# A change to a kernel

A Trainium2 kernel in raw Bass. Each change is traced through the code before it is run; then its result is given, and at the end why.

## The inputs

From the reference program:

~~~python
D_MODEL = 1024
BATCH = 1
SEQ = 256
DEPTH = 2
GRID_W = 64
PLE_DIM = 256
N_EVEN = (DEPTH + 1) // 2
N_ODD = DEPTH // 2
EPS = 1e-6
RWKV_HEADS = 8
RWKV_HEAD_DIM = 64
RWKV_WIDTH = RWKV_HEADS * RWKV_HEAD_DIM
DECAY_RANK = 64
ICLR_RANK = 64
GATE_RANK = 128
RWKV_SHIFT_COLS = 3 * RWKV_WIDTH + DECAY_RANK + ICLR_RANK
RWKV_COLS = RWKV_SHIFT_COLS + GATE_RANK
RWKV_GN_EPS = 64e-5
HYENA_WIDTH = D_MODEL - RWKV_WIDTH
HYENA_COLS = 3 * HYENA_WIDTH
SHORT_CONV = 3
FILTER_EMB = 17
FILTER_HIDDEN = 64
DECAY_MIN = math.log(1e-2) / 1.5
DECAY_MAX = math.log(1e-2) / 0.3
IN_COLS = RWKV_COLS + HYENA_COLS
NA_HEADS = 16
NA_HEAD_DIM = D_MODEL // NA_HEADS
NA_WIN_ROWS_MAX = 8
NA_WIN_COLS = 16
D_FF = 2816
FFN_CONV = 3
CTX_LEN = 256
N_MOD = 9
ROPE_THETA = 10000.0
BLOCK_Q = 128
GQA_HEADS = 6
GQA_KV_HEADS = 2
GQA_HEAD_DIM = 64
GQA_Q = GQA_HEADS * GQA_HEAD_DIM
GQA_KV = GQA_KV_HEADS * GQA_HEAD_DIM
GQA_IN = GQA_Q + 2 * GQA_KV
CONV_DIM = 256
CONV_GROUPS = 4
CONV_WIDTH = 3
def setup_inputs(seed=0):
    out = dict(first_inputs(seed))
    for name, value in second_inputs(seed + 1).items():
        if name != "x":
            out[name + "_2"] = value
    return out
def setup_inputs(seed=0):
    import zlib
    import numpy as np
    out = dict(_drawn_inputs(seed))
    spreads = {}
    factors = {'rwkv_w_up': 4.934,
     'rwkv_a0': 4.645,
     'rwkv_k_k': 8.0,
     'rwkv_k_a': 8.0,
     'rwkv_ln_w': 8.0,
     'rwkv_ln_b': 8.0,
     'hy_f_freq': 3.119,
     'na_norm': 8.0,
     'na_q_g': 8.0,
     'na_k_g': 8.0,
     'na_rpb': 4.855,
     'ffn_norm': 3.578,
     'ffn_conv_b': 3.535,
     'ple_norm': 8.0,
     'ctx_2': 5.774,
     'b_mod_2': 3.608,
     'g_norm_2': 8.0,
     'gqa_g_q_2': 64.0,
     'gqa_g_k_2': 64.0,
     'conv_b_2': 64.0,
     'mla_g_cq_2': 64.0,
     'mla_g_ckv_2': 64.0,
     'mla_w_uq_2': 4.699,
     'mla_g_qn_2': 64.0,
     'mla_g_kn_2': 64.0,
     'mla_g_qr_2': 64.0,
     'mla_g_kr_2': 64.0}
    for name, (base, spread) in spreads.items():
        noise = np.random.default_rng([zlib.crc32(name.encode()), seed]).standard_normal(out[name].shape)
        drawn = base * np.exp(spread * noise) if base else spread * noise
        out[name] = __import__('jax').numpy.asarray(drawn.astype(out[name].dtype))
    for name, factor in factors.items():
        out[name] = (out[name] * factor).astype(out[name].dtype)
    return out
~~~

## The kernel

This version passes the check below. Parts that the changes do not touch are left out, as marked.

~~~python
import math
from collections import namedtuple
import numpy as np
import concourse.bass as bass
from concourse import mybir
F32 = mybir.dt.float32
I32 = mybir.dt.int32
ALU = mybir.AluOpType
ACT = mybir.ActivationFunctionType
AX = mybir.AxisListType
D, L, CTX, DEPTH = 1024, 256, 256, 2
T2 = CTX + L
KT = D // 128
# ... lines 14 to 22 left out
FT = D_FF // 128
PLE = 256
GRID_W, NA_HEADS, NA_KW = 64, 16, 16
RPB_R, RPB_C = 15, 31
# ... lines 27 to 29 left out
MH = 6
MK = NOPE + ROPE
# ... lines 32 to 50 left out
        self.sem = nc.alloc_semaphore(name)
        self.n = self.planned = 0
    def reserve(self, count):
        base, self.planned = self.planned, self.planned + count * self.step
        return lambda i: base + (i + 1) * self.step
    def on(self, instruction):
        instruction.then_inc(self.sem, self.step)
        self.n += self.step
Group = namedtuple("Group", "bank free_at done_at freed_at")
Block = namedtuple("Block", "slot arrived_at reuse_at groups")
def bcast(ap, n):
    return ap.unsqueeze(1).to_broadcast([ap.shape[0], n, ap.shape[1]])
def area(t, at, *shape):
    n = int(np.prod(shape))
    assert at + n <= t.shape[1], (at, n, t.shape)
    v = t[:, at:at + n]
    if len(shape) == 2:
        v = v.rearrange("p (a b) -> p a b", a=shape[0])
    elif len(shape) == 3:
        v = v.rearrange("p (a b c) -> p a b c", a=shape[0], b=shape[1])
    elif len(shape) == 4:
        v = v.rearrange("p (a b c d) -> p a b c d", a=shape[0], b=shape[1], c=shape[2])
    return v
def build(nc, ins, out):
    te, ve, ac, gp, sp = nc.tensor, nc.vector, nc.scalar, nc.gpsimd, nc.sync
    signals = []
    def signal(name, step=1):
        signals.append(Signal(nc, name, step))
        return signals[-1]
    acc = [nc.alloc_psum_tensor(f"acc{b}", [128, 512], F32) for b in range(4)]
    aux = [nc.alloc_psum_tensor(f"aux{b}", [128, 512], F32) for b in range(4)]
    slots = [nc.alloc_sbuf_tensor(f"weights{s}", [128, SLOT], F32) for s in range(RING)]
    x = nc.alloc_sbuf_tensor("sb_x", [128, KT, T2], F32)
    xn = nc.alloc_sbuf_tensor("sb_xn", [128, KT * T2], F32)
    big = nc.alloc_sbuf_tensor("sb_big", [128, FT * T2], F32)
    work = nc.alloc_sbuf_tensor("sb_work", [128, 12800], F32)
    col = nc.alloc_sbuf_tensor("sb_cols", [128, NCOL], F32)
    mod = nc.alloc_sbuf_tensor("sb_mod", [128, DEPTH * 72, 2], F32)
    ident = nc.alloc_sbuf_tensor("sb_ident", [128, 128], F32)
    ones = nc.alloc_sbuf_tensor("sb_ones", [128, 128], F32)
    blk64 = nc.alloc_sbuf_tensor("sb_blk64", [128, 128], F32)
    headm = nc.alloc_sbuf_tensor("sb_headm", [128, 320], F32)
    rope = nc.alloc_sbuf_tensor("sb_rope", [128, 4, T2], F32)
# ... lines 94 to 100 left out
    def mm(o, lhsT, rhs, start=True, stop=True):
        return te.matmul(o, lhsT, rhs, start=start, stop=stop, skip_group_check=True)
# ... lines 103 to 105 left out
    msk_in, rpb_in = signal("masks_arrived", 16), signal("rpb_arrived", 16)
# ... lines 107 to 110 left out
    acc_free = [signal(f"acc_free{b}") for b in range(4)]
    ones_set, eps_set = signal("ones_set"), signal("eps_set")
    v_step, a_step = signal("vector_step"), signal("scalar_step")
    last_done, n_groups = [], [0]
    def block(groups, loads=1, banks=(0, 1, 2, 3)):
# ... lines 116 to 118 left out
        for _ in range(groups):
# ... lines 120 to 133 left out
        for dst, src in pairs:
            weights_in[blk.slot].on(sp.dma_start(dst, src))
    def tensor_group(g, rows, ready=None):
        if g.free_at:
            te.wait_ge(acc_free[g.bank].sem, g.free_at)
        for n, (lhsT, rhs) in enumerate(rows):
            if ready is not None:
                sig, value = ready(n)
                te.wait_ge(sig.sem, value)
# ... lines 143 to 150 left out
    def sync_wide(plan, w, kt=KT):
        wv = w.rearrange("(k p) n -> p k n", p=128)
        for blk, at, n in plan:
# ... lines 154 to 182 left out
        W = T2 - N.t0
# ... lines 184 to 193 left out
    def scalar_norm(N):
        W = T2 - N.t0
# ... lines 196 to 204 left out
        ac.wait_ge(a_step.sem, a_step.n)
        rstd_set.on(ac.activation(rstd, rstd, ACT.Exp, scale=-0.5))
# ... lines 207 to 225 left out
    def tensor_wide(plan, rhs, ready):
        for blk, at, n in plan:
            te.wait_ge(weights_in[blk.slot].sem, blk.arrived_at)
            t = k_tiles(blk.slot, 0, KT, n)
            for i, g in enumerate(blk.groups):
                c = 128 * i
                tensor_group(g, [(t(k, c, min(c + 128, n)), rhs(k)) for k in range(KT)],
                             ready if at == 0 and i == 0 else None)
# ... lines 234 to 337 left out
    def scalar_filter(i):
# ... lines 339 to 341 left out
        elif i == 11:
            ac.wait_ge(filt_ss.sem, filt_ss_at(0))
            a_step.on(ac.activation(f_rn, f_rn, ACT.Ln, bias=eps_col))
            ac.wait_ge(a_step.sem, a_step.n)
# ... lines 346 to 348 left out
        for blk, at, n in mix_in:
# ... lines 350 to 413 left out
    def vector_hyena():
        last = mix_groups[-1]
        ve.wait_ge(acc_free[last.bank].sem, last.freed_at)
# ... lines 417 to 462 left out
    def scalar_gate_input():
        ac.wait_ge(filt_ready.sem, filt_ready_at(3))
        g = mix_groups[13]
        ac.wait_ge(acc_free[g.bank].sem, g.freed_at)
# ... lines 467 to 613 left out
    def scalar_prepare(p):
# ... lines 615 to 617 left out
        a_step.on(ac.activation(dm, t1, ACT.Exp, scale=-DECAY_C))
        a_step.on(ac.activation(di, t0, ACT.Exp, scale=DECAY_C))
        a_step.on(ac.activation(dd_next, t0, ACT.Exp, scale=-DECAY_C))
        ac.wait_ge(pd_key.sem, pd_key_at(p))
        ac.wait_ge(a_step.sem, a_step.n)
        a_step.on(ac.activation(kk, k_, ACT.Copy, scale=cols("k_k", 1, p)))
        pd_kksq.on(ac.activation(t0, k_, ACT.Square, scale=cols("k_k", 1, p)))
# ... lines 625 to 628 left out
        ac.wait_ge(a_step.sem, a_step.n)
        pd_unit.on(ac.activation(t1, t1, ACT.Exp, scale=-0.5))
# ... lines 631 to 714 left out
    def tensor_scan(p, other, ahead):
# ... lines 716 to 718 left out
        for src, at, sig in ((kk, 0, sc_bk), (k_, 2, sc_mk)):
# ... lines 720 to 728 left out
        for n, (src, bank) in enumerate(((v_, b0), (None, b1), (kk, aux[0]), (k_, aux[1]))):
# ... lines 730 to 740 left out
        for u, hp, g, tt in UNITS:
# ... lines 742 to 777 left out
        for _ in ahead:
# ... lines 779 to 784 left out
        for u, hp, g, tt in UNITS:
# ... lines 786 to 840 left out
        for c in range(1, 4):
            tt, par = divmod(c, 2)
            for g in range(2):
                for hp in range(2):
                    w = 64 * (2 * g + tt)
                    st = gd_[half(hp), g, 0, :] if c == 1 else st_next[half(hp), c - 2, g, :]
# ... lines 847 to 872 left out
        for _ in ahead:
# ... lines 874 to 886 left out
        for sig, prod, dst, at in ((sc_nn, sc_bk_at(p), nn, 0), (sc_mn, sc_mk_at(p), mn, 2)):
# ... lines 888 to 917 left out
        for _ in ahead:
# ... lines 919 to 950 left out
        for _ in tensor_prepare(0):
# ... lines 952 to 959 left out
        for _ in scalar_prepare(0):
# ... lines 961 to 967 left out
        for _ in vector_prepare(0):
# ... lines 969 to 972 left out
    def gpsimd_rope():
        gp.wait_ge(sc_out.sem, sc_out_at(NP - 1))
        g = mod_blocks[-1][2].groups[0]
        gp.wait_ge(acc_free[g.bank].sem, g.freed_at)
# ... lines 977 to 981 left out
        s.reserve(CT) for s in (gn_sum, gn_cent, gn_sq, gn_var, gn_rstd, ya_ready))
# ... lines 983 to 1014 left out
    def scalar_group_norm():
# ... lines 1016 to 1018 left out
        for ct in range(CT):
            ac.wait_ge(gn_var.sem, gn_var_at(ct))
            a_step.on(ac.activation(gn_rs[:, ct, :], aux[ct][:, L:2 * L], ACT.Ln, scale=1.0 / HD, bias=gn_eps))
            ac.wait_ge(a_step.sem, a_step.n)
# ... lines 1023 to 1070 left out
    def scalar_conv_ffn(F):
        scalar_norm(F.norm)
        for n, g in enumerate(F.groups):
# ... lines 1074 to 1078 left out
            mid_tap.on(ac.activation(u, acc[g.bank][:, 0:L], ACT.Identity, scale=cols("ffn_cw", 1, 132 * F.i + 44 + t),
                                     bias=cols("ffn_cb", 1, 44 * F.i + t)))
            if half == 0:
                ac.wait_ge(acc_free[g.bank].sem, g.freed_at)
                gelu_set.on(ac.activation(u, u, ACT.Gelu_apprx_tanh))
    def vector_conv_ffn(F):
        vector_norm(F.norm)
        for n, g in enumerate(F.groups):
# ... lines 1087 to 1092 left out
            if half:
                ve.wait_ge(acc_free[g.bank].sem, g.freed_at)
# ... lines 1095 to 1116 left out
    def tensor_ple(E):
        te.wait_ge(p_in.sem, E.p)
        te.wait_ge(weights_in[E.proj.slot].sem, E.proj.arrived_at)
# ... lines 1120 to 1134 left out
    def vector_ple(E):
        vector_norm(E.norm)
        for n, g in enumerate(flat(E.gate)):
            sg = ple_sg[:, n % 4, :]
            ve.wait_ge(acc_free[g.bank].sem, g.freed_at)
# ... lines 1140 to 1144 left out
    class Heads:
# ... lines 1146 to 1151 left out
        def done(self, i):
            if self.turn_no[i] is None:
                return hn_scaled, self.at[3](i)
            return hn_done, self.rot[2](self.turn_no[i])
    def head_views(Hn, i):
        raw = Hn.items[i][0]
        s, dk, W = i % 2, raw.shape[0], raw.shape[1]
# ... lines 1159 to 1162 left out
    def tensor_heads(Hn, i):
        for j, what in each(Hn, i):
            raw, sq, rs, ps, dk, W = head_views(Hn, j)
            _, a, _, blk, rot, _ = Hn.items[j]
            if what == "norm":
                te.wait_ge(hn_sq.sem, Hn.at[0](j))
                if j >= 2:
                    sig, value = Hn.done(j - 2)
                    te.wait_ge(sig.sem, value)
# ... lines 1172 to 1175 left out
    def vector_heads(Hn, i):
        for j, what in each(Hn, i):
            raw, sq, rs, ps, dk, W = head_views(Hn, j)
            _, a, gain, _, rot, ready = Hn.items[j]
            if what == "square":
                ve.wait_ge(ready[0].sem, ready[1])
                if j >= 2:
                    sig, value = Hn.done(j - 2)
                    ve.wait_ge(sig.sem, value)
# ... lines 1185 to 1195 left out
    def scalar_heads(Hn, i):
        for j, what in each(Hn, i):
            raw, sq, rs, ps, dk, W = head_views(Hn, j)
            a = Hn.items[j][1]
            if what == "norm":
# ... lines 1201 to 1203 left out
                a_step.on(ac.activation(rs[:, a:W], ps[:, a:], ACT.Ln, scale=1.0 / HD, bias=eps_col[0:dk]))
                ac.wait_ge(a_step.sem, a_step.n)
                hn_rstd.on(ac.activation(rs[:, a:W], rs[:, a:W], ACT.Exp, scale=-0.5))
    def gpsimd_heads(Hn):
        for j in range(len(Hn.items)):
            if Hn.turn_no[j] is not None:
# ... lines 1210 to 1223 stand in the diff
        def __init__(self, x_ready):
            self.norm = Norm(CTX, xv_l, lambda k, h: cols("na_norm", 1, k), x_ready)
            self.qk = wide_plan(2 * D)
            groups = flat(self.qk)
            self.heads = Heads([(na_qk[:, n, :], 0, na_qs if n < 8 else cols("na_k_g"), blk64[:], None,
                                 (acc_free[g.bank], g.freed_at)) for n, g in enumerate(groups)], na_sq, na_rs)
# ... lines 1230 to 1238 stand in the diff
        w = ins["na_w_qkv"][0]
        sync_wide(N.qk, w[:, 0:2 * D])
        wv = w[:, 2 * D:3 * D].rearrange("(k p) n -> p k n", p=128)
        for b, blk in enumerate(N.v):
            sync_load(blk, [(slots[blk.slot][:, :].rearrange("p (k n) -> p k n", k=KT), wv[:, :, 512 * b:512 * b + 512])])
        sync_wide(N.proj, ins["na_w_out"][0])
    def gpsimd_neighbours(N):
        for sig, value in N.norm.x_ready:
            gp.wait_ge(sig.sem, value)
        rp = ins["na_rpb"][0]
        for ip in range(2):
            for h in range(NA_HEADS):
                src = bass.AP(rp.tensor, h * RPB_R * RPB_C + (5 - ip) * RPB_C + 15 - (GRID_W - 1),
# ... lines 1252 to 1254 left out
    def tensor_neighbours(N):
        tensor_norm(N.norm)
        n = 0
        for blk, at, width in N.qk:
            te.wait_ge(weights_in[blk.slot].sem, blk.arrived_at)
            t = k_tiles(blk.slot, 0, KT, width)
            for i, g in enumerate(blk.groups):
                tensor_group(g, [(t(k, 128 * i, 128 * i + 128), xv_l[:, k, :]) for k in range(KT)],
                             N.norm.ready if n == 0 else None)
                tensor_heads(N.heads, n)
                n += 1
        for blk in N.v:
            te.wait_ge(weights_in[blk.slot].sem, blk.arrived_at)
            t = k_tiles(blk.slot, 0, KT, 512)
            for tt, g in enumerate(blk.groups):
# ... lines 1270 to 1315 stand in the diff
        for n, g in enumerate(groups):
# ... lines 1317 to 1395 stand in the diff
    half_gate = small[:, 48:64].rearrange("p (k s) -> p k s", s=2)
    class HalfFfn:
        def __init__(self, l, j, t0, x_ready, extra=None):
            self.l, self.j, self.t0, self.W = l, j, t0, T2 - t0
            m0 = self.m0 = 72 * l + (0 if j == 0 else 48)
            self.xv = area(xn, 0, KT, self.W)
            self.hid = area(big, 0, FT, self.W)
# ... lines 1403 to 1424 left out
    def scalar_half_ffn(F):
        scalar_norm(F.norm)
        for f in range(FT):
            g = F.groups[2 * f]
            ac.wait_ge(acc_full.sem, g.done_at)
            if f >= 2:
                sig, value = F.hid_ready(f - 2)
                ac.wait_ge(sig.sem, value)
            acc_free[g.bank].on(ac.activation(F.sg[:, f % 2, :], acc[g.bank][:, 0:F.W], ACT.Silu))
    def vector_half_ffn(F):
        sig, value = F.norm.x_ready[KT - 1]
        ve.wait_ge(sig.sem, value)
# ... lines 1437 to 1439 left out
        for f in range(FT):
            g, u = F.groups[2 * f], F.groups[2 * f + 1]
            ve.wait_ge(acc_full.sem, u.done_at)
            ve.wait_ge(acc_free[g.bank].sem, g.freed_at)
# ... lines 1444 to 1457 left out
    FH = FT // 2
# ... lines 1459 to 1507 left out
    def tensor_fast(F, following):
        tensor_norm(F.norm)
        hid = area(big, 0, FT, T2)
        for i in range(F.n):
# ... lines 1512 to 1517 left out
            src, kt = (xv_w, 4) if up else (hid, FH)
            b11, t3, b21, b22 = src[:, 0:kt, 0:L], src[:, 0:kt, L:T2], src[:, kt:2 * kt, 0:L], src[:, kt:2 * kt, L:T2]
            operands = {1: (a11, b11), 2: (a12, b21), 3: (s4, b22), 4: (a22, t4), 5: (s1, t1), 6: (s2, t2), 7: (s3, t3)}
            banks = {1: bank_a, 2: bank_a, 3: bank_e, 4: bank_c, 5: bank_d, 6: bank_b, 7: bank_c}
            for q in PRODUCTS:
# ... lines 1523 to 1541 left out
                for k in range(kt):
                    if i == 0 and q == 1 and k == 0:
                        sig, value = F.norm.ready(KT - 1)
                        te.wait_ge(sig.sem, value)
# ... lines 1546 to 1554 left out
    def scalar_fast(F, following):
        scalar_norm(F.norm)
        for i in range(F.n):
            s = i % 2
            ac.wait_ge(F.done[i, 1][0].sem, F.done[i, 1][1])
# ... lines 1560 to 1564 left out
            if i < FT:
                ac.wait_ge(F.done[i, 2][0].sem, F.done[i, 2][1])
# ... lines 1567 to 1574 left out
    def vector_fast(F):
        hid = area(big, 0, FT, T2)
        sig, value = F.norm.x_ready[KT - 1]
        def weight_sums(i):
# ... lines 1579 to 1582 left out
            if 2 <= i < FT:
                ve.wait_ge(F.done[i - 2, 5][0].sem, F.done[i - 2, 5][1])
            elif i > FT:
                ve.wait_ge(F.done[i - 1, 5][0].sem, F.done[i - 1, 5][1])
# ... lines 1587 to 1601 left out
        ve.wait_ge(sig.sem, value)
# ... lines 1603 to 1606 left out
        sig, value = F.norm.ready(KT - 1)
        ve.wait_ge(sig.sem, value)
        activation_sums(xv_w, 4, sum_x)
        for i in range(F.n):
# ... lines 1611 to 1620 left out
            if down >= 0:
                ve.wait_ge(F.done[i, 2][0].sem, F.done[i, 2][1])
                add_back(2 * down, 0, bank_a[:, 0:L])
            ve.wait_ge(st_u.sem, F.u(i))
            ve.wait_ge(F.done[i, 6][0].sem, F.done[i, 6][1])
            v_step.on(ve.tensor_tensor(u, u, bank_b[:, 0:L], ALU.add))
            ve.wait_ge(v_step.sem, v_step.n)
            ve.wait_ge(F.done[i, 7][0].sem, F.done[i, 7][1])
            st_v.on(ve.tensor_tensor(v, u, bank_c[:, 0:L], ALU.add))
            ve.wait_ge(F.done[i, 5][0].sem, F.done[i, 5][1])
# ... lines 1631 to 1641 left out
            ve.wait_ge(F.done[i, 4][0].sem, F.done[i, 4][1])
            st_c21.on(ve.tensor_tensor(u, u, bank_c[:, 0:L], ALU.add))
            ve.wait_ge(st_c21.sem, st_c21.n)
            if i < FT:
                ve.wait_ge(st_g2.sem, F.g2(i))
                st_hid.on(ve.tensor_tensor(hid[:, i, L:T2], g2, v, ALU.mult))
                ve.wait_ge(st_g1.sem, F.g1(i))
                st_hid.on(ve.tensor_tensor(hid[:, i, 0:L], g1, u, ALU.mult))
            else:
                add_back(2 * down + 1, 0, u)
# ... lines 1652 to 1658 stand in the diff
    mx_vturn, mx_vset, mx_conv = signal("gqa_values_turned"), signal("gqa_values_set"), signal("short_conv_done")
    LATENTS = ((0, 3, QL, "g_cq"), (3, 2, KVL, "g_ckv"))
    class Mixing:
        def __init__(self, l, need_ctx, x_ready, hooked=False):
            self.l, self.need_ctx, self.m0 = l, need_ctx, 72 * l + 24
            q0 = self.q0 = 0 if need_ctx else CTX
# ... lines 1665 to 1670 left out
            mla = (headm[0:MK, 96:192], rope[0:MK, 2, 0:L], rope[0:MK, 3, 0:L])
            free = lambda grp: (acc_free[grp.bank], grp.freed_at)
            self.gqa = Heads([(mx_q[:, t, :], q0, cols("gq", 1, l), blk64[:], gqa, free(g[min(t + 1, 2)])) for t in range(3)]
# ... lines 1674 to 1676 left out
            self.uq, self.ukv = block(MH), block(MH + 4)
            self.mla = Heads([(mx_q[0:MK, 3 + h, :], q0, cols("g_mq", 1, l), headm[0:MK, 0:MK], mla, free(self.uq.groups[h])) for h in range(MH)]
                             + [(mx_k[0:MK, 1 + h, :], 0, cols("g_mk", 1, l), headm[0:MK, 0:MK], mla, free(self.ukv.groups[h])) for h in range(MH)],
# ... lines 1680 to 1687 stand in the diff
        def span(self, n):
            return 0 if self.need_ctx or n in (3, 4) or n >= 14 else CTX
    def sync_mixing(M):
        l = M.l
        sync_wide(M.w_in, ins["w_in_2"][l])
        sync_load(M.uq, [(slots[M.uq.slot][:, 0:3 * MH * MK].rearrange("p (k n) -> p k n", k=3),
# ... lines 1694 to 1703 left out
    def head_of(M, m):
        j, n = divmod(m, 4)
        hp = n % 2
        if n < 2:
            r = slice(64 * hp, 64 * hp + 64)
            return (mx_q[r, j, :], mx_k[r, 0, :], lambda kt: mx_vt[:, kt, 64 * hp:64 * hp + 64], hp, j, 64 ** -0.5)
        c = 128 + 128 * j + 64 * hp
        return (mx_q[0:MK, 2 * j + 3 + hp, :], mx_k[0:MK, 2 * j + 1 + hp, :], lambda kt: mx_vt[:, kt, c:c + 64], hp, 5 + j, MK ** -0.5)
    def head_ready(M, m):
        j, n = divmod(m, 4)
        if n < 2:
            return [M.gqa.done(j), M.gqa.done(3)]
        return [M.mla.done(2 * j + n % 2), M.mla.done(MH + 2 * j + n % 2)]
    def tensor_mixing(M):
        tensor_norm(M.norm)
        n = 0
        for blk, at, width in M.w_in:
# ... lines 1721 to 1730 left out
        te.wait_ge(acc_free[g.bank].sem, g.freed_at)
# ... lines 1732 to 1750 left out
        for i, g in enumerate(M.ukv.groups):
# ... lines 1752 to 1760 left out
            for t, (lhsT, rhs) in enumerate(rows):
                o = acc[g.bank][0:64, :] if i < MH else acc[g.bank][:, 0:384]
                ins_ = mm(o, lhsT, rhs, t == 0, t == 1)
            acc_full.on(ins_)
# ... lines 1765 to 1808 stand in the diff
        for b, blk in enumerate(M.proj):
            te.wait_ge(weights_in[blk.slot].sem, blk.arrived_at)
# ... lines 1811 to 1813 left out
    def scalar_mixing(M):
# ... lines 1815 to 1837 left out
        for i, (n0, nn, width, gname) in enumerate(LATENTS):
# ... lines 1839 to 1842 left out
            ac.wait_ge(a_step.sem, a_step.n)
            lat_rstd.on(ac.activation(rs, rs, ACT.Exp, scale=-0.5))
        for h, g in enumerate(M.uq.groups):
            ac.wait_ge(acc_full.sem, g.done_at)
            acc_free[g.bank].on(ac.copy(mx_q[0:MK, 3 + h, M.q0:], acc[g.bank][0:MK, 0:T2 - M.q0]))
            scalar_heads(M.mla, h)
        for i, g in enumerate(M.ukv.groups):
            if i < MH:
# ... lines 1851 to 1881 stand in the diff
        vector_norm(M.norm)
        if l == 0:
# ... lines 1884 to 1887 left out
        ve.wait_ge(acc_free[g.bank].sem, g.freed_at)
# ... lines 1889 to 1903 left out
        for t in range(5):
            g, a = M.groups[11 + t], M.span(11 + t)
            ve.wait_ge(acc_free[g.bank].sem, g.freed_at)
# ... lines 1907 to 1915 left out
        for n in range(MH):
            vector_heads(M.mla, n)
        for i, g in enumerate(M.ukv.groups):
            vector_heads(M.mla, MH + i)
# ... lines 1920 to 1954 stand in the diff
    near = Neighbours(ple0.x_ready)
    ffn1 = ConvFfn(1, near.x_ready)
# ... lines 1957 to 1959 left out
    half01 = FastFfn(0, 1, mix0.x_ready, squares=area(big, 0, KT, T2))
# ... lines 1961 to 1993 left out
        for M in (mix0, mix1):
# ... lines 1995 to 2016 left out
        for sig, loads in (
                (const_in, [(col[:], ins["cols"]), (ident[:], ins["c_ident"]), (blk64[:], ins["c_blk64"]), (headm[:], ins["c_headm"])]),
                (hy_in, [(feats[0:17], ins["c_feats"]), (fw[0:17, 0, :], ins["hy_f_w1"][0]),
                         (fw[0:64, 1, :], ins["hy_f_w2"][0]), (fw[0:64, 2, :], ins["hy_f_w3"][0]),
                         (w4[0:64], ins["hy_f_w4"][0]), (decay, ins["c_decay"])]),
                (x_in, [(x[:, :, CTX:T2], ins["xT"].rearrange("(k p) t -> p k t", p=128))]),
# ... lines 2023 to 2073 left out
        assert s.planned in (0, s.n), (s.name, s.planned, s.n)
def tables():
    f = np.float32
    ident = np.eye(128, dtype=f)
# ... lines 2078 to 2095 left out
    for at, n, r0 in ((0, 64, 0), (0, 64, 64), (2, 32, 64)):
        half = n // 2
        inv = (1.0 / (f(10000.0) ** (np.arange(0, half, 2, dtype=f) / f(half)))).astype(f)
# ... lines 2099 to 2110 left out
    inv = [np.cos(th.T) / L, np.sin(th.T) / L]
# ... lines 2112 to 2114 left out
    before, upto = (s < tt).astype(f), (s <= tt).astype(f)
# ... lines 2116 to 2124 left out
    def put(name, v, at=0):
# ... lines 2126 to 2129 left out
    def rows(name, v, at=0, r0=0):
        v = np.asarray(v)
        out[r0:r0 + v.shape[-1], COL[name] + at] = v
    both = lambda v: np.concatenate([v, v])
# ... lines 2134 to 2201 left out
~~~

## The check

Each version is built for the chip and then run in the instruction-level simulator with its race detector on. The run must end, and the outputs must be finite and agree with the reference within bounds. A version can fail by a data race, a semaphore race, a deadlock, NaN or inf, wrong values, a read of memory that it has not written, or a refusal by the build. The simulator fills memory that was never written with NaN and refuses most reads of bytes that still belong to an earlier tile. The race detector takes semaphore waits and drains, with what follows from them, as order. Queue order serves between TensorE's matmuls and transposes, except in the row-tile case below; on another engine it does not order a compute instruction's write after an earlier compute instruction's read, whatever the distance. It also counts as data races, when nothing orders them, two engines on one PSUM bank and 32-partition quadrant, reads included; two matmuls from different row tiles of one tiling mode into one bank and quadrant; and two Pool instructions in which different Q7 cores both read or both write the same 16 partitions, the cores being counted from each operand's start partition. A wait on an engine's compute instruction covers its earlier compute instructions. Most reads of SBUF or PSUM bytes last written under another tensor's name are refused, padding included.

## Change 1, to the kernel above

~~~diff
--- before.py
+++ after.py
@@ -1210,14 +1210,15 @@
                 raw, rot = Hn.items[j][0], Hn.items[j][4]
                 gp.wait_ge(hn_rot.sem, Hn.rot[0](Hn.turn_no[j]))
                 hn_cos.on(gp.tensor_tensor(raw[:, CTX:], raw[:, CTX:], rot[1], ALU.mult))
-    at_sc, at_neg, at_exp, at_dg = signal("scores_ready"), signal("score_max_ready"), signal("scores_exponentiated"), signal("inverse_sums_ready")
-    at_turn, at_ptv, at_pta, at_val, at_out = signal("weights_turned"), signal("weights_copied_by_vector"), signal("weights_copied_by_scalar"), signal("values_summed"), signal("head_out_copied")
+    at_sc, at_neg, at_exp = signal("scores_ready"), signal("score_max_ready"), signal("scores_exponentiated")
+    at_div, at_turn, at_copy = signal("weights_divided"), signal("weights_turned"), signal("turned_copied")
+    at_val, at_out = signal("values_summed"), signal("heads_out_copied")
     at_bias = signal("scores_biased")
     na_qk, na_vt, na_o = area(big, 0, 16, L), area(big, 16 * L, 2, D), area(big, 16 * L + 2 * D, KT, L)
     na_bias, na_cm = area(work, 0, NA_HEADS, 6 * 64), area(work, 6144, 64)
     na_sq, na_rs = area(work, 6208, 2, L), area(work, 6720, 2, L)
     na_qh = area(work, 7232, KT, L)
-    na_e, na_pt, na_dg, na_st = area(work, 9280, 2, 512), area(work, 10304, 2, 512), area(work, 11328, 2, 2, 128), area(work, 11840, 32)
+    na_e, na_pt, na_st = area(work, 9280, 4, 512), area(xn, 2048, 4, 512), area(work, 11840, 4, 8)
     na_qs = small[:, 2:3]
     qs_set, na_qh_set, na_bias_set = signal("query_gain_set"), signal("queries_reversed"), signal("column_mask_added")
     class Neighbours:
@@ -1230,9 +1231,10 @@
             self.v = [block(2) for _ in range(2)]
             self.qh, self.bias = na_qh_set.reserve(KT), na_bias_set.reserve(NA_HEADS)
             n = NA_HEADS
-            (self.sc, self.neg, self.exp, self.dg, self.turn, self.ptv, self.val, self.out, self.biased) = (
-                s.reserve(n) for s in (at_sc, at_neg, at_exp, at_dg, at_turn, at_ptv, at_val, at_out, at_bias))
-            self.banks = [acc_free[b].planned for b in range(2)]
+            (self.sc, self.neg, self.exp, self.div, self.turn, self.copy, self.biased) = (
+                s.reserve(n) for s in (at_sc, at_neg, at_exp, at_div, at_turn, at_copy, at_bias))
+            self.val, self.out = at_val.reserve(n // 2), at_out.reserve(n // 2)
+            self.banks = [acc_free[b].planned for b in range(4)]
             self.proj = wide_plan(D)
             self.x_ready = x_of(flat(self.proj))
     def sync_neighbours(N):
@@ -1270,46 +1272,51 @@
                 tensor_group(g, [(xv_l[:, k, 128 * tt:128 * tt + 128], t(k, 0, 512)) for k in range(KT)])
                 tensor_heads(N.heads, n)
                 n += 1
-        def scores(n):
-            b, p, r = n % 2, n // 2, slice(64 * (n % 2), 64 * (n % 2) + 64)
-            if n < 2:
-                te.wait_ge(acc_free[b].sem, N.banks[b])
-            else:
-                te.wait_ge(at_bias.sem, N.biased(n - 2))
+        def scores(p):
             te.wait_ge(na_qh_set.sem, N.qh(p))
             sig, value = N.heads.done(8 + p)
             te.wait_ge(sig.sem, value)
+            for n in (2 * p, 2 * p + 1):
+                if n < 4:
+                    te.wait_ge(acc_free[n].sem, N.banks[n])
+                else:
+                    te.wait_ge(at_bias.sem, N.biased(n - 4))
             for t in range(2):
-                ins_ = mm(acc[b][:, L * t:L * t + L], na_qh[r, p, 128 * t:128 * t + 128], na_qk[r, 8 + p, :])
-            at_sc.on(ins_)
-        last = N.v[1].groups[1]
-        te.wait_ge(acc_free[last.bank].sem, last.freed_at)
+                for hp in range(2):
+                    r = slice(64 * hp, 64 * hp + 64)
+                    ins_ = mm(acc[(2 * p + hp) % 4][:, L * t:L * t + L], na_qh[r, p, 128 * t:128 * t + 128], na_qk[r, 8 + p, :])
+                    if t:
+                        at_sc.on(ins_)
+        def values(p):
+            te.wait_ge(at_copy.sem, N.copy(2 * p + 1))
+            if p >= 2:
+                te.wait_ge(at_out.sem, N.out(p - 2))
+            c = L * (p % 2)
+            for kt in range(2):
+                for hp in range(2):
+                    n = 2 * p + hp
+                    ins_ = mm(aux[3][64 * hp:64 * hp + 64, c:c + L], na_vt[:, kt, 64 * n:64 * n + 64],
+                              area(na_pt[:, n % 4, :], 0, 2, L)[:, kt, :], kt == 0, kt == 1)
+            at_val.on(ins_)
+        sig, value = N.heads.done(15)
+        te.wait_ge(sig.sem, value)
         scores(0)
         scores(1)
         for n in range(NA_HEADS):
-            b, p, hp = n % 2, n // 2, n % 2
-            te.wait_ge(at_dg.sem, N.dg(n))
-            if n >= 2:
-                te.wait_ge(at_ptv.sem, N.ptv(n - 2))
-            else:
-                sig, value = N.heads.done(15)
-                te.wait_ge(sig.sem, value)
+            te.wait_ge(at_div.sem, N.div(n))
+            if n >= 3:
+                te.wait_ge(at_copy.sem, N.copy(n - 3))
             for kt in range(2):
                 for i in range(2):
                     c = 128 * (kt * 2 + i)
-                    ins_ = mm(aux[b][:, c:c + 128], na_e[:, b, L * i + 128 * kt:L * i + 128 * kt + 128], na_dg[:, b, i, :])
+                    ins_ = te.transpose(aux[n % 3][:, c:c + 128], na_e[:, n % 4, L * i + 128 * kt:L * i + 128 * kt + 128], ident[:])
             at_turn.on(ins_)
-            if n + 2 < NA_HEADS:
-                scores(n + 2)
-            te.wait_ge(at_ptv.sem, N.ptv(n))
-            if n:
-                te.wait_ge(at_out.sem, N.out(n - 1))
-            for kt in range(2):
-                ins_ = mm(aux[3][64 * hp:64 * hp + 64, L * hp:L * hp + L], na_vt[:, kt, 64 * n:64 * n + 64],
-                          na_pt[:, kt, L * hp:L * hp + L], kt == 0, kt == 1)
-            at_val.on(ins_)
-        te.wait_ge(at_bias.sem, N.biased(NA_HEADS - 1))
-        tensor_wide(N.proj, lambda k: na_o[:, k, :], lambda k: (at_out, N.out(2 * k + 1)))
+            if n % 2 == 0 and n + 4 < NA_HEADS:
+                scores(n // 2 + 2)
+            if n % 2 and n >= 3:
+                values(n // 2 - 1)
+        values(NA_HEADS // 2 - 1)
+        tensor_wide(N.proj, lambda k: na_o[:, k, :], lambda k: (at_out, N.out(k)))
     def scalar_neighbours(N):
         scalar_norm(N.norm)
         groups = flat(N.qk)
@@ -1317,79 +1324,78 @@
             ac.wait_ge(acc_full.sem, g.done_at)
             acc_free[g.bank].on(ac.copy(na_qk[:, n, :], acc[g.bank][:, 0:L]))
             scalar_heads(N.heads, n)
+            p = n - 3
+            if 0 <= p < KT:
+                sig, value = N.heads.done(p)
+                ac.wait_ge(sig.sem, value)
+                na_qh_set.on(ac.copy(na_qh[:, p, :].rearrange("p (r c) -> p r c", c=GRID_W)[:, :, ::-1],
+                                     na_qk[:, p, :].rearrange("p (r c) -> p r c", c=GRID_W)))
         scalar_heads(N.heads, len(groups))
-        def exps(n):
-            b = n % 2
-            ac.wait_ge(at_neg.sem, N.neg(n))
-            for i in range(2):
-                e = na_e[:, b, L * i:L * i + L]
-                ins_ = ac.activation(e, e, ACT.Exp, bias=na_st[:, 6 + 2 * b + i:7 + 2 * b + i], scale=1.0,
-                                     accum_out=na_st[:, 12 + 2 * b + i:13 + 2 * b + i])
-                (at_exp if i else a_step).on(ins_)
         ac.preload_act_table_set(NAT_LOG)
-        for p in range(KT):
-            sig, value = N.heads.done(p)
-            ac.wait_ge(sig.sem, value)
-            na_qh_set.on(ac.copy(na_qh[:, p, :].rearrange("p (r c) -> p r c", c=GRID_W)[:, :, ::-1],
-                                 na_qk[:, p, :].rearrange("p (r c) -> p r c", c=GRID_W)))
-            if p == 0:
-                exps(0)
-                exps(1)
-        for n in range(NA_HEADS):
-            p, hp = n // 2, n % 2
-            if n + 2 < NA_HEADS:
-                exps(n + 2)
-            ac.wait_ge(at_val.sem, N.val(n))
-            r = slice(64 * hp, 64 * hp + 64)
-            src = aux[3][r, L * hp:L * hp + L].rearrange("p (r c) -> p r c", c=GRID_W)[:, :, ::-1]
-            at_out.on(ac.copy(na_o[r, p, :].rearrange("p (r c) -> p r c", c=GRID_W), src))
+        for n in range(NA_HEADS + 2):
+            if n < NA_HEADS:
+                ac.wait_ge(at_neg.sem, N.neg(n))
+                for i in range(2):
+                    e = na_e[:, n % 4, L * i:L * i + L]
+                    ins_ = ac.activation(e, e, ACT.Exp, bias=na_st[:, n % 4, 2 + i:3 + i], scale=1.0,
+                                         accum_out=na_st[:, n % 4, 4 + i:5 + i])
+                    (at_exp if i else a_step).on(ins_)
+            if n >= 2:
+                m = n - 2
+                ac.wait_ge(at_turn.sem, N.turn(m))
+                if m >= 4:
+                    ac.wait_ge(at_val.sem, N.val(m // 2 - 2))
+                at_copy.on(ac.copy(na_pt[:, m % 4, :], aux[m % 3][:]))
+                if m % 2 and m >= 3:
+                    p = m // 2 - 1
+                    ac.wait_ge(at_val.sem, N.val(p))
+                    src = aux[3][:, L * (p % 2):L * (p % 2) + L].rearrange("p (r c) -> p r c", c=GRID_W)[:, :, ::-1]
+                    at_out.on(ac.copy(na_o[:, p, :].rearrange("p (r c) -> p r c", c=GRID_W), src))
+        p = NA_HEADS // 2 - 1
+        ac.wait_ge(at_val.sem, N.val(p))
+        src = aux[3][:, L * (p % 2):L * (p % 2) + L].rearrange("p (r c) -> p r c", c=GRID_W)[:, :, ::-1]
+        at_out.on(ac.copy(na_o[:, p, :].rearrange("p (r c) -> p r c", c=GRID_W), src))
     def vector_neighbours(N):
         vector_norm(N.norm)
         qs_set.on(ve.tensor_scalar(na_qs, cols("na_q_g"), HD ** -0.5, None, ALU.mult))
         ve.wait_ge(qs_set.sem, qs_set.n)
         for n in range(16):
             vector_heads(N.heads, n)
+            if n == 8:
+                ve.wait_ge(rpb_in.sem, 16 * 33)
+            for h in range(2 * n - 16, 2 * n - 14) if n >= 8 else ():
+                b6 = na_bias[:, h, :].rearrange("p (j c) -> p j c", j=6)
+                na_bias_set.on(ve.tensor_tensor(b6, b6, bcast(na_cm, 6), ALU.add))
         for j, g in enumerate(N.v[0].groups + N.v[1].groups):
             b, tt = divmod(j, 2)
             if j == 0:
                 vector_heads(N.heads, 16)
             ve.wait_ge(acc_full.sem, g.done_at)
             acc_free[g.bank].on(ve.tensor_copy(na_vt[:, tt, 512 * b:512 * b + 512], acc[g.bank][:]))
-        ve.wait_ge(rpb_in.sem, 16 * 33)
-        for h in range(NA_HEADS):
-            b6 = na_bias[:, h, :].rearrange("p (j c) -> p j c", j=6)
-            na_bias_set.on(ve.tensor_tensor(b6, b6, bcast(na_cm, 6), ALU.add))
-        def softmax(n):
-            b = n % 2
-            e = na_e[:, b, 0:2 * L].rearrange("p (i w) -> p i w", i=2)
-            src = acc[b][:, 0:2 * L].rearrange("p (i w) -> p i w", i=2)
-            top, neg, tot, inv = (na_st[:, c + 2 * b:c + 2 * b + 2] for c in (0, 6, 12, 18))
-            ve.wait_ge(at_sc.sem, N.sc(n))
-            ve.wait_ge(na_bias_set.sem, N.bias(n))
-            if n >= 2:
-                ve.wait_ge(at_turn.sem, N.turn(n - 2))
-            for t in range(2):
-                ins_ = ve.tensor_tensor(e[:, t, :], src[:, t, :], na_bias[:, n, 64 * (2 - 2 * t):64 * (6 - 2 * t)], ALU.add)
-                (at_bias if t else v_step).on(ins_)
-            ve.wait_ge(at_bias.sem, at_bias.n)
-            v_step.on(ve.tensor_reduce(top, e, AX.X, ALU.max))
-            ve.wait_ge(v_step.sem, v_step.n)
-            at_neg.on(ve.tensor_scalar(neg, top, -1.0, None, ALU.mult))
-            ve.wait_ge(at_exp.sem, N.exp(n))
-            v_step.on(ve.reciprocal(inv, tot))
-            ve.wait_ge(v_step.sem, v_step.n)
-            at_dg.on(ve.tensor_tensor(na_dg[:, b, 0:2, :], bcast(ident[:], 2), inv.unsqueeze(2).to_broadcast([128, 2, 128]), ALU.mult))
-        softmax(0)
-        softmax(1)
-        for n in range(NA_HEADS):
-            b = n % 2
-            ve.wait_ge(at_turn.sem, N.turn(n))
-            if n >= 2:
-                ve.wait_ge(at_val.sem, N.val(n - 2))
-            src = aux[b][:].rearrange("p (k q) -> p k q", k=2)
-            at_ptv.on(ve.tensor_copy(na_pt[:, :, L * b:L * b + L], src))
-            if n + 2 < NA_HEADS:
-                softmax(n + 2)
+        ve.wait_ge(na_bias_set.sem, na_bias_set.n)
+        for n in range(NA_HEADS + 1):
+            if n < NA_HEADS:
+                e, st = area(na_e[:, n % 4, :], 0, 2, L), na_st[:, n % 4, :]
+                src = area(acc[n % 4], 0, 2, L)
+                ve.wait_ge(at_sc.sem, N.sc(n))
+                if n >= 4:
+                    ve.wait_ge(at_turn.sem, N.turn(n - 4))
+                for t in range(2):
+                    ins_ = ve.tensor_tensor(e[:, t, :], src[:, t, :], na_bias[:, n, 64 * (2 - 2 * t):64 * (6 - 2 * t)], ALU.add)
+                    (at_bias if t else v_step).on(ins_)
+                ve.wait_ge(at_bias.sem, at_bias.n)
+                v_step.on(ve.tensor_reduce(st[:, 0:2], e, AX.X, ALU.max))
+                ve.wait_ge(v_step.sem, v_step.n)
+                at_neg.on(ve.tensor_scalar(st[:, 2:4], st[:, 0:2], -1.0, None, ALU.mult))
+            if n:
+                m = n - 1
+                e, st = na_e[:, m % 4, :], na_st[:, m % 4, :]
+                ve.wait_ge(at_exp.sem, N.exp(m))
+                v_step.on(ve.reciprocal(st[:, 6:8], st[:, 4:6]))
+                ve.wait_ge(v_step.sem, v_step.n)
+                for i in range(2):
+                    ei = e[:, L * i:L * i + L]
+                    (at_div if i else v_step).on(ve.tensor_scalar(ei, ei, st[:, 6 + i:7 + i], None, ALU.mult))
         vector_add_back(flat(N.proj), CTX, T2)
     half_sg = area(work, 0, 2, T2)
     gsc = small[:, 32:48].rearrange("p (k s) -> p k s", s=2)
@@ -1652,7 +1658,8 @@
     mx_q, mx_k = area(big, 0, 9, T2), area(big, 9 * T2, 7, T2)
     mx_vt, mx_sc, mx_lr = area(work, 0, 4, 512), area(work, 2048, 6, T2), area(work, 5120, 5, T2)
     mx_sq, mx_rs = area(work, 7680, 2, T2), area(work, 8704, 2, T2)
-    mx_e, mx_pt, mx_dg, mx_st = area(work, 9728, 3, 512), area(work, 5120, 4, 512), area(work, 11264, 3, 2, 128), area(work, 12032, 32)
+    mx_e, mx_st = area(work, 9728, 4, 512), area(work, 11776, 4, 8)
+    mx_pt = [area(work, 5120, 4, 512), area(work, 7680, 4, 512), area(big, 16 * T2, 4, 512)]
     mx_o = xv_w
     lat_sqb, lat_rs2 = area(xn, 0, 5, T2), area(xn, 5 * T2, T2)
     lat_sq, lat_sum, lat_rstd, lat_done = signal("latent_squared"), signal("latent_square_sum"), signal("latent_rstd"), signal("latent_scaled")
@@ -1680,8 +1687,11 @@
                              mx_sq, mx_rs)
             self.tiles = ([(0, (0, 1), CTX, 0)] if need_ctx else []) + [(1, (2,), T2, 256), (2, (3,), T2, 384)]
             ng = self.ng = len(self.tiles)
-            self.sc, self.neg, self.exp, self.dg, self.turn = (s.reserve(12 * ng) for s in (at_sc, at_neg, at_exp, at_dg, at_turn))
-            self.ptv, self.pta, self.val, self.out = at_ptv.reserve(12 * (ng - 1)), at_pta.reserve(12), at_val.reserve(12), at_out.reserve(6)
+            self.units = [(p, gi, hp) for p in range(6) for gi in range(ng) for hp in range(2)]
+            n = self.n = len(self.units)
+            self.sc, self.neg, self.exp, self.div, self.turn, self.copy = (
+                s.reserve(n) for s in (at_sc, at_neg, at_exp, at_div, at_turn, at_copy))
+            self.val, self.out = at_val.reserve(6), at_out.reserve(6)
             self.banks = [acc_free[b].planned for b in range(4)]
             self.proj = [block(4, loads=3) for _ in range(2)]
             self.x_ready = x_of([g for blk in self.proj for g in blk.groups])
@@ -1765,44 +1775,55 @@
             tensor_heads(M.mla, MH + i)
         for b in range(4):
             te.wait_ge(acc_free[b].sem, M.banks[b])
-        def scores(m):
-            q, k, v, hp, ot, scale = head_of(M, m)
-            for sig, value in head_ready(M, m):
-                te.wait_ge(sig.sem, value)
-            for gi, (b, tiles, W, _) in enumerate(M.tiles):
-                if m:
-                    te.wait_ge(at_exp.sem, M.exp((m - 1) * M.ng + gi))
-                for i, t in enumerate(tiles):
-                    ins_ = mm(acc[b][:, W * i:W * i + W], q[:, 128 * t:128 * t + 128], k[:, 0:W])
-                at_sc.on(ins_)
-        scores(0)
-        for m in range(12):
-            q, k, v, hp, ot, scale = head_of(M, m)
-            for gi, (b, tiles, W, _) in enumerate(M.tiles):
-                n = len(tiles)
-                te.wait_ge(at_dg.sem, M.dg(m * M.ng + gi))
-                if m and gi < M.ng - 1:
-                    te.wait_ge(at_ptv.sem, M.ptv((m - 1) * (M.ng - 1) + gi))
-                elif m:
-                    te.wait_ge(at_pta.sem, M.pta(m - 1))
-                elif gi == 0:
-                    sig, value = M.mla.done(2 * MH - 1)
+        def scores(units):
+            for u in units:
+                p, gi, hp = M.units[u]
+                for sig, value in head_ready(M, 2 * p + hp):
                     te.wait_ge(sig.sem, value)
-                for kt in range(W // 128):
-                    for i in range(n):
-                        c = 128 * (kt * n + i)
-                        ins_ = mm(aux[b][:, c:c + 128], mx_e[:, b, W * i + 128 * kt:W * i + 128 * kt + 128], mx_dg[:, b, i, :])
-                at_turn.on(ins_)
-            if m < 11:
-                scores(m + 1)
-            te.wait_ge(at_ptv.sem, M.ptv((m + 1) * (M.ng - 1) - 1))
-            te.wait_ge(at_pta.sem, M.pta(m))
-            if hp == 0 and m:
-                te.wait_ge(at_out.sem, M.out(m // 2 - 1))
+                if u >= 4:
+                    te.wait_ge(at_exp.sem, M.exp(u - 4))
+            _, tiles, W, _ = M.tiles[gi]
+            for i, t in enumerate(tiles):
+                for u in units:
+                    p, gi, hp = M.units[u]
+                    q, k, v, _, ot, scale = head_of(M, 2 * p + hp)
+                    ins_ = mm(acc[u % 4][:, W * i:W * i + W], q[:, 128 * t:128 * t + 128], k[:, 0:W])
+                    if i == len(tiles) - 1:
+                        at_sc.on(ins_)
+        def scores_from(u):
+            if u < M.n and M.units[u][0] % 2:
+                scores([u])
+            elif u < M.n and u % 2 == 0:
+                scores([u, u + 1])
+        def values(p):
+            te.wait_ge(at_copy.sem, M.copy((p + 1) * 2 * M.ng - 1))
+            if p:
+                te.wait_ge(at_out.sem, M.out(p - 1))
             for kt in range(4):
                 a = M.q0 if kt < 2 else CTX
-                ins_ = mm(aux[3][64 * hp:64 * hp + 64, a:T2], v(kt), mx_pt[:, kt, a:T2], kt == 0, kt == 3)
+                for hp in range(2):
+                    v = head_of(M, 2 * p + hp)[2]
+                    ins_ = mm(aux[3][64 * hp:64 * hp + 64, a:T2], v(kt), mx_pt[(2 * p + hp) % 3][:, kt, a:T2], kt == 0, kt == 3)
             at_val.on(ins_)
+        for u in range(4):
+            scores_from(u)
+        sig, value = M.mla.done(2 * MH - 1)
+        te.wait_ge(sig.sem, value)
+        for u in range(M.n):
+            p, gi, hp = M.units[u]
+            _, tiles, W, _ = M.tiles[gi]
+            te.wait_ge(at_div.sem, M.div(u))
+            if u >= 3:
+                te.wait_ge(at_copy.sem, M.copy(u - 3))
+            for kt in range(W // 128):
+                for i in range(len(tiles)):
+                    c = 128 * (kt * len(tiles) + i)
+                    ins_ = te.transpose(aux[u % 3][:, c:c + 128], mx_e[:, u % 4, W * i + 128 * kt:W * i + 128 * kt + 128], ident[:])
+            at_turn.on(ins_)
+            scores_from(u + 4)
+            if p and u % (2 * M.ng) == 1:
+                values(p - 1)
+        values(5)
         lo = M.q0
         rhs = lambda k: (mx_sc[:, 1 + k, lo:] if k in (3, 4) else mx_o[:, k, lo:])
         ready = lambda k: ((mx_conv, M.conv(1)) if k in (3, 4) else (at_out, M.out(2 * k if k < 3 else 2 * (k - 5) + 1)))
@@ -1851,31 +1872,32 @@
                 ac.wait_ge(acc_full.sem, g.done_at)
                 acc_free[g.bank].on(ac.copy(mx_k[0:64, 1 + i, :], acc[g.bank][0:64]))
             scalar_heads(M.mla, MH + i)
-        def exps(m):
-            scale = head_of(M, m)[5]
-            for gi, (b, tiles, W, _) in enumerate(M.tiles):
-                n = len(tiles)
-                ac.wait_ge(at_neg.sem, M.neg(m * M.ng + gi))
-                if m:
-                    ac.wait_ge(at_turn.sem, M.turn((m - 1) * M.ng + gi))
-                for i in range(n):
-                    ins_ = ac.activation(mx_e[:, b, W * i:W * i + W], acc[b][:, W * i:W * i + W], ACT.Exp,
-                                         bias=mx_st[:, 6 + 2 * b + i:7 + 2 * b + i], scale=scale,
-                                         accum_out=mx_st[:, 12 + 2 * b + i:13 + 2 * b + i])
-                    (at_exp if i == n - 1 else a_step).on(ins_)
-        exps(0)
-        b, tiles, W, at = M.tiles[-1]
-        for m in range(12):
-            q, k, v, hp, ot, scale = head_of(M, m)
-            ac.wait_ge(at_turn.sem, M.turn((m + 1) * M.ng - 1))
-            if m:
-                ac.wait_ge(at_val.sem, M.val(m - 1))
-            at_pta.on(ac.copy(mx_pt[:, 0:4, at:at + 128], aux[b][:].rearrange("p (k q) -> p k q", k=4)))
-            if m < 11:
-                exps(m + 1)
-            if hp:
-                ac.wait_ge(at_val.sem, M.val(m))
-                at_out.on(ac.copy(mx_o[:, ot, M.q0:], aux[3][:, M.q0:]))
+        for s in range(M.n + 2):
+            if s < M.n:
+                p, gi, hp = M.units[s]
+                _, tiles, W, _ = M.tiles[gi]
+                scale = head_of(M, 2 * p + hp)[5]
+                ac.wait_ge(at_neg.sem, M.neg(s))
+                if s >= 4:
+                    ac.wait_ge(at_turn.sem, M.turn(s - 4))
+                for i in range(len(tiles)):
+                    ins_ = ac.activation(mx_e[:, s % 4, W * i:W * i + W], acc[s % 4][:, W * i:W * i + W], ACT.Exp,
+                                         bias=mx_st[:, s % 4, 2 + i:3 + i], scale=scale, accum_out=mx_st[:, s % 4, 4 + i:5 + i])
+                    (at_exp if i == len(tiles) - 1 else a_step).on(ins_)
+            if s >= 2:
+                u = s - 2
+                p, gi, hp = M.units[u]
+                _, tiles, W, at = M.tiles[gi]
+                ac.wait_ge(at_turn.sem, M.turn(u))
+                if 2 * p + hp >= 3:
+                    ac.wait_ge(at_val.sem, M.val((2 * p + hp - 3) // 2))
+                at_copy.on(ac.copy(mx_pt[(2 * p + hp) % 3][:, 0:W // 128, at:at + 128 * len(tiles)],
+                                   area(aux[u % 3], 0, W // 128, 128 * len(tiles))))
+                if p and u % (2 * M.ng) == 2:
+                    ac.wait_ge(at_val.sem, M.val(p - 1))
+                    at_out.on(ac.copy(mx_o[:, head_of(M, 2 * p - 2)[4], M.q0:], aux[3][:, M.q0:]))
+        ac.wait_ge(at_val.sem, M.val(5))
+        at_out.on(ac.copy(mx_o[:, head_of(M, 10)[4], M.q0:], aux[3][:, M.q0:]))
     def vector_mixing(M):
         l, q0 = M.l, M.q0
         vector_scales(l, 1, M.m0 + 8)
@@ -1920,35 +1942,25 @@
             if i >= MH:
                 ve.wait_ge(acc_full.sem, g.done_at)
                 acc_free[g.bank].on(ve.tensor_copy(mx_vt[:, i - MH, 128:512], acc[g.bank][:, 0:384]))
-        def softmax(m):
-            scale = head_of(M, m)[5]
-            for gi, (b, tiles, W, _) in enumerate(M.tiles):
-                n = len(tiles)
-                src = acc[b][:, 0:n * W].rearrange("p (i w) -> p i w", i=n)
-                top, neg = (mx_st[:, c + 2 * b:c + 2 * b + n] for c in (0, 6))
-                ve.wait_ge(at_sc.sem, M.sc(m * M.ng + gi))
-                v_step.on(ve.tensor_reduce(top, src, AX.X, ALU.max))
+        for s in range(M.n + 1):
+            if s < M.n:
+                p, gi, hp = M.units[s]
+                _, tiles, W, _ = M.tiles[gi]
+                n, st = len(tiles), mx_st[:, s % 4, :]
+                ve.wait_ge(at_sc.sem, M.sc(s))
+                v_step.on(ve.tensor_reduce(st[:, 0:n], area(acc[s % 4], 0, n, W), AX.X, ALU.max))
                 ve.wait_ge(v_step.sem, v_step.n)
-                at_neg.on(ve.tensor_scalar(neg, top, -scale, None, ALU.mult))
-            for gi, (b, tiles, W, _) in enumerate(M.tiles):
-                n = len(tiles)
-                tot, inv = (mx_st[:, c + 2 * b:c + 2 * b + n] for c in (12, 18))
-                ve.wait_ge(at_exp.sem, M.exp(m * M.ng + gi))
-                v_step.on(ve.reciprocal(inv, tot))
+                at_neg.on(ve.tensor_scalar(st[:, 2:2 + n], st[:, 0:n], -head_of(M, 2 * p + hp)[5], None, ALU.mult))
+            if s:
+                u = s - 1
+                _, tiles, W, _ = M.tiles[M.units[u][1]]
+                n, st = len(tiles), mx_st[:, u % 4, :]
+                ve.wait_ge(at_exp.sem, M.exp(u))
+                v_step.on(ve.reciprocal(st[:, 6:6 + n], st[:, 4:4 + n]))
                 ve.wait_ge(v_step.sem, v_step.n)
-                if m:
-                    ve.wait_ge(at_turn.sem, M.turn((m - 1) * M.ng + gi))
-                at_dg.on(ve.tensor_tensor(mx_dg[:, b, 0:n, :], bcast(ident[:], n), inv.unsqueeze(2).to_broadcast([128, n, 128]), ALU.mult))
-        softmax(0)
-        for m in range(12):
-            for gi, (b, tiles, W, at) in enumerate(M.tiles[:-1]):
-                n = len(tiles)
-                ve.wait_ge(at_turn.sem, M.turn(m * M.ng + gi))
-                if m:
-                    ve.wait_ge(at_val.sem, M.val(m - 1))
-                at_ptv.on(ve.tensor_copy(mx_pt[:, 0:W // 128, at:at + 128 * n], aux[b][:, 0:n * W].rearrange("p (k q) -> p k q", k=W // 128)))
-            if m < 11:
-                softmax(m + 1)
+                for i in range(n):
+                    e = mx_e[:, u % 4, W * i:W * i + W]
+                    (at_div if i == n - 1 else v_step).on(ve.tensor_scalar(e, e, st[:, 6 + i:7 + i], None, ALU.mult))
         vector_gated_add([g for blk in M.proj for g in blk.groups], q0, lambda k, h: mod[:, M.m0 + 16 + k, h:h + 1])
     ffn0 = ConvFfn(0, x_ready)
     ple0 = Ple(0, ffn0.x_ready)
~~~

### Trace

1. The diff, in order.
 - Signals: `at_dg`, `at_ptv`, `at_pta` go; `at_div` and `at_copy` come.
 - Neighbour buffers: `na_e` becomes four slots (work 9280 to 11328), `na_pt` moves to xn 2048 to 4096, `na_st` is 4 by 8 at work 11840.
 - Reservations: 16 each for sc, neg, exp, div, turn, copy and biased; 8 each for val and out; `banks` over four accumulators.
 - `tensor_neighbours`: scores by head pair into acc[n % 4], transposes into aux[n % 3], values by pair into aux[3] at column `L * (p % 2)`.
 - `scalar_neighbours`: query reversal moves into the projection loop; exps, weight copies and output copies are pipelined.
 - `vector_neighbours`: mask additions move earlier; the weights are divided in place.
 - Mixing: buffers, `units`, and the same pipeline on tensor, scalar and vector, with three `mx_pt` slots.

2. Neighbour space. `na_qh` ends at 7232 + 2048 = 9280, where `na_e` starts; `na_e` ends at 11328; `na_st` spans 11840 to 11872, inside 12800. `na_pt` ends at xn 4096, equal to KT * T2 = 4096. Every region fits its tensor.

3. Query reversal. Is `done(p)` with `p = n - 3` reachable inside the loop? The final `vector_heads(N.heads, 16)` and `scalar_heads(N.heads, 16)` suggest each item finishes one call later; `each` itself is left out. At n = 3 item 0 has had its following calls, and the vector loop there waits only on groups already freed. n = 3 to 10 gives p = 0 to 7, eight increments against `reserve(KT)`. No block shows in the printed lines.

4. Mask additions. `range(2 * n - 16, 2 * n - 14)` gives heads 0, 1 at n = 8 and 14, 15 at n = 15: sixteen. `rpb_in` at 16 * 33 is awaited first, and `na_bias_set.n` before the score loop. Closed.

5. Scores. `scores(0)` waits on `N.banks` for acc 0 and 1, `scores(1)` for acc 2 and 3. These totals are taken after the four value blocks' groups are planned, so they replace the removed wait on `last` for `na_vt`. The two heads of a pair sit on partitions 0 to 63 and 64 to 127, thus on different row tiles, and go to different banks, such as acc[0] and acc[1]. Head 4 reuses acc[0] after `biased(0)`. The increments under `if t` come head by head in order. No conflict among the score banks.

6. Transposes. Head 3 writes aux[0] after `copy(0)`; its input na_e[3] is divided before `div(3)`. Scalar's copy of m waits `turn(m)`. Slot m % 4 of `na_pt` is rewritten at m = 4 after `val(0)`, which covers heads 0 and 1. On vector, iteration 4 rewrites na_e[0] after `turn(0)`. These rings hold.

7. Does the pipeline block? Tensor at n = 0 waits `div(0)`, made in vector iteration 1 from `sc(1)` and `exp(0)`; `scores(2)` then needs `biased(0)` and `biased(1)`, both already due. Tensor at n = 3 runs turn(3), then `values(0)` waits `copy(1)`, made by scalar step 3. Scalar step 5 copies m = 3, then waits `val(0)`. At the end step 17 has m = 15 and p = 6; the trailing lines do p = 7. Eight outs, eight vals. No cycle is seen.

8. aux[3] in the values. The tensor lines are
 `te.wait_ge(at_copy.sem, N.copy(2 * p + 1))`
 `if p >= 2: te.wait_ge(at_out.sem, N.out(p - 2))`
 `c = L * (p % 2)`.
 Scalar, after `copy(m)` with m odd, waits `val(p)` and reads `aux[3][:, L * (p % 2):...]`. Does anything keep the write of pair 1 off scalar's read of pair 0?

9. By hand. Pair 0 fills columns 0 to 255, pair 1 columns 256 to 511. The tensor is [128, 512] F32, 2 KiB per partition, so both halves are one bank. The Trainium skill's PSUM page says two engines on one bank and quadrant collide even at disjoint columns, and that guards go by bank. Scalar step 5 is: exps(5), wait turn(3), `copy(3)`, wait val(0), read aux[3] for `out(0)`. Tensor at n = 5 is: wait `div(5)`, wait `copy(2)`, transposes, then `values(1)`, which waits `copy(3)` and has no out wait as p = 1.

10. Can another wait supply the order? `copy(3)` stands before the out(0) read on scalar's queue, so it covers only earlier work. `div(5)` follows `exp(5)`, the start of the same step, also earlier. `scores(4)` at n = 4 waits `biased(4)` and `biased(5)`, vector work depending on no later scalar instruction than `exp(4)`. No wait reached by tensor follows out(0). The write of pair 1 and the read of pair 0 therefore touch all four quadrants of aux[3] unordered. The removed code waited `N.out(n - 1)` before each values group, which serialized the bank.

11. Middle and last trips. `values(4)` waits `out(2)` and `copy(9)`; out(3), the other half, follows `copy(9)` in the same scalar step. `values(7)` waits `out(5)` and `copy(15)`, with out(6) still open. The same pattern recurs for each pair.

12. Projection. The removed `at_bias` wait before it is replaced by the chain copy(15), turn(15), div(15), which follows biased(15). `N.out(k)` matches one out per pair. Closed.

13. Mixing. `values(p)` waits `out(p - 1)`, so aux[3] is serialized there. With ng = 3, `values(0)` is issued at u = 7, scalar's head 3 waits `val(0)` after turn(7), and out(0) comes at u = 8. With ng = 2 these are u = 5 and 6. `mx_pt[2]` ends at 8192 + 2048 = 10240 of 11264 in big; `mx_pt[1]` ends at 9728, where `mx_e` starts. Row-tile pairs use distinct acc banks, with reuse after `exp(u - 4)`. The ready indices 2k and 2(k - 5) + 1 match pair order. Nothing fails here.

14. Weighing. The only fault found is the unordered TensorE write against ScalarE read on aux[3] in the neighbour attention. It exists on every schedule as a missing order, and a detector working on waits should report it before any value is compared. The forecast is a data race of the PSUM bank kind.

Verdict before the run: it fails with a data race (chance of passing: 4 in 100).

### Result

The version failed with a data race.

~~~text
PsumBankConflict: PSUM bank conflict (core 0): PE WRITE(aux3) and the earlier Activation READ(aux3) both use PSUM bank 7, partitions 0-31, and nothing orders them: the earlier instruction is Activation instruction #404 and engine PE is only synchronized with Activation instructions through #403.
Prior Instruction I-12056 : ACT TensorCopy wait:S[values_summed]>=1 out=[dt.float32@sb_big_set+6144:[[11264, 128], [1, 256]]] in=[dt.float32@aux3_set+63:[[512, 128], [64, 4], [-1, 64]]]  update:S[heads_out_copied]++1
Current Instruction I-4650 :  PE Matmult wait:S[turned_copied]>=4 out=[dt.float32@aux3_set+256:[[512, 64], [1, 256]]] in=[dt.float32@sb_xn_set+3072:[[4096, 128], [1, 256]], dt.float32@sb_big_set+4224:[[11264, 128], [1, 64]]] start_tensor_calc=True stop_tensor_calc=False tile_size=(128, 64) tile_position=(0, 0) 
~~~

## Trying a fix

Steps 8 to 10 found this fault: I-12056 is `at_out` for pair 0, Activation #404, and I-4650 is the first matmul of `values(1)`, whose `turned_copied>=4` covers Activation only through #403. Step 11's later pairs need the same wait on `N.out(p - 1)`.

~~~diff
--- before.py
+++ after.py
@@ -1290,6 +1290,6 @@
         def values(p):
             te.wait_ge(at_copy.sem, N.copy(2 * p + 1))
-            if p >= 2:
-                te.wait_ge(at_out.sem, N.out(p - 2))
+            if p:
+                te.wait_ge(at_out.sem, N.out(p - 1))
             c = L * (p % 2)
             for kt in range(2):
~~~

Each pair's first write to `aux[3]` now follows scalar's read of the pair before. No cycle arises: `out(p - 1)` comes in scalar step 2p + 3, which needs score, turn and copy counts that tensor reaches before `values(p)`; `values(7)` needs `out(6)` from step 17. Counts and space stay unchanged. The remaining risk is a fault hidden later, in the mixing part or in left-out lines around the moved buffers; the printed waits there look closed. Chance of passing: 85 in 100.

The patched version passed the check.

The run confirms that the new wait removes the reported conflict and that nothing else fails in the simulator; the patched version was not run on a chip. The try names the counts behind `out(p - 1)` loosely: scalar raises the copy counts itself, and step 2p + 3 waits for `turn(2p + 1)`, `val(p - 1)` and, while it still has exponentials, `neg(2p + 3)`, all of which rest on tensor work issued before `values(p)`. The patch cures the fault with one count per pair. It gives up the overlap of `values(p)` with the output copy of pair p - 1, which the alternating halves were to allow. A second bank for odd pairs would need one taken from a ring, since `acc[n % 4]` and `aux[n % 3]` fill the other seven.

## Why change 1 failed

The rule comes from the check: two engines on one PSUM bank and 32-partition quadrant with nothing to order them count as a race, reads included, so disjoint columns do not help. `N.out(p - 2)` protected only the reuse of the same columns. The kernel before the change also alternated halves, but waited `N.out(n - 1)` before each values group after the first.

A run on a chip can be harmed too: the Trainium skill's PSUM page says overlapping accesses of two engines to one bank and quadrant raise `PSUM_COLLISION` even at disjoint columns, and colliding reads mostly return wrong data. Whether the two would overlap in time here was not tested.

The trace in hindsight. The forecast was right, and steps 8 to 10 decided it. Step 5 miscounts if "the four value blocks' groups" means four blocks: `[block(2) for _ in range(2)]` is two blocks of two groups. Step 11's "recurs for each pair" is too wide: `values(0)` has no earlier read in this loop, so the pattern holds for pairs 1 to 7. Step 10's "before each values group" has the same slip, as `if n:` skipped the first. Step 3 leans on `each`, which is left out, and its "waits only on groups already freed" overlooks the printed wait on `Hn.done(j - 2)` in `vector_heads`. The patched version's pass settles, for the simulator, the doubts about query reversal, pipeline blocking and the mixing buffers.

To carry over. When a change alternates column halves of one PSUM tensor between pipelined writes and another engine's reads, check whether both halves lie in one 2 KiB bank; if so, and if the write and the read share a 32-partition quadrant, each write must be ordered against the read of the other half too.
